# A change to a kernel

A Trainium2 kernel in raw Bass. Each change is traced through the code before it is run; then its result is given, and at the end why.

## The inputs

From the reference program:

~~~python
D_MODEL = 1024
BATCH = 1
SEQ = 2048
DEPTH = 1
D_MIX = D_MODEL
D_A = D_MIX // 4
D_B = D_MIX // 4
D_C = D_MIX // 2
A_HEADS = 4
A_HEAD_DIM = D_A // A_HEADS
SGU_CHUNK = 128
CONV_WIDTH = 31
C_HEADS = 4
C_HEAD_DIM = D_C // C_HEADS
HGRN_CHUNK = 64
LN_EPS = 1e-5
DEEPNORM_ALPHA = (2 * DEPTH) ** 0.25
DEEPNORM_BETA = (8 * DEPTH) ** -0.25
SPLIT_SIZES = (D_A, D_A, D_A, D_B, D_B, D_B, D_C, D_C, D_C, D_C)
D_IN = 3 * D_A + 3 * D_B + 4 * D_C
_first_inputs = first_inputs
_narrow_inputs = first_inputs
D_MIX_2 = D_MODEL
POOL_WINDOWS = (2, 4, 8, 16)
N_POOL_GROUPS = len(POOL_WINDOWS)
POOL_WIDTH = D_MIX_2 // 4
POOL_GROUP = POOL_WIDTH // N_POOL_GROUPS
DIFF_WIDTH = D_MIX_2 // 2
DIFF_HEAD_DIM = 64
DIFF_HEADS = DIFF_WIDTH // (2 * DIFF_HEAD_DIM)
SB_WIDTH = D_MIX_2 - POOL_WIDTH - DIFF_WIDTH
SB_HEAD_DIM = 64
SB_HEADS = SB_WIDTH // SB_HEAD_DIM
D_IN_2 = POOL_WIDTH + 3 * DIFF_WIDTH + 3 * SB_WIDTH
D_FF = -(-(8 * D_MODEL) // (3 * 256)) * 256
Q_BLOCK = 128
def setup_inputs(seed=0):
    out = dict(first_inputs(seed))
    for name, value in second_inputs(seed + 1).items():
        if name != "x":
            out[name + "_2"] = value
    return out
def setup_inputs(seed=0):
    import zlib
    import numpy as np
    out = dict(_drawn_inputs(seed))
    spreads = {}
    factors = {'lam_q2_2': 64.0, 'lam_k2_2': 64.0}
    for name, (base, spread) in spreads.items():
        noise = np.random.default_rng([zlib.crc32(name.encode()), seed]).standard_normal(out[name].shape)
        drawn = base * np.exp(spread * noise) if base else spread * noise
        out[name] = __import__('jax').numpy.asarray(drawn.astype(out[name].dtype))
    for name, factor in factors.items():
        out[name] = (out[name] * factor).astype(out[name].dtype)
    return out
~~~

## The kernel

This version passes the check below. Parts that the changes do not touch are left out, as marked.

~~~python
import itertools
from contextlib import ExitStack
import concourse.bass as bass
from concourse import mybir
import numpy as np
ACT = mybir.ActivationFunctionType
ALU = mybir.AluOpType
AX = mybir.AxisListType
F32 = mybir.dt.float32
F32R = mybir.dt.float32r
BF16 = mybir.dt.bfloat16
I32 = mybir.dt.int32
S, D, T, F = 2048, 1024, 1024, 2816
ALPHA = 2.0 ** 0.25
BIG = 1e30
PAR = {}
_n = 0
for _name, _w in (("conv_w", 62), ("conv_b", 2), ("conv_g", 2), ("conv_bb", 2), ("hg_g", 4), ("hg_lb", 4),
                  ("sgu_g", 2), ("pool_s", 2), ("diff_g", 1), ("sb_g", 1), ("invcnt", 32), ("hmask", 192),
                  ("ident", 128), ("pool_w", 256)):
    PAR[_name] = (_n, _n + _w)
    _n += _w
NPAR = _n
# ... lines 24 to 32 left out
UNITS = ["s0", "s1", "d0", "d1", "d2", "d3"]
LEVELS = (0, 1, 2, 4, 8, 16)
XPOS = [2, 3, 6, 7, 0, 1, 4, 5]
SHARED = {name: sem for sem, names in (
# ... lines 37 to 57 left out
class Tally:
    def __init__(self, make):
        self.make, self.sem, self.value, self.n, self.met, self.counted = make, {}, {}, {}, {}, False
    def up(self, name, *key, by=1):
        sem = SHARED.get(name, name)
        if sem not in self.sem:
            self.sem[sem] = self.make(sem)
        self.n[sem] = self.n.get(sem, 0) + by
        if self.counted:
            assert self.value[name, key] == self.n[sem], (name, key)
        else:
            assert (name, key) not in self.value, (name, key)
            self.value[name, key] = self.n[sem]
        return self.sem[sem], by
    def at(self, name, *key):
        if not self.counted:
            return None, 1
        return self.sem[SHARED.get(name, name)], self.value[name, key]
    def new(self, engine, marks):
        best = {}
        for name, *key in marks if self.counted else ():
            sem = engine, SHARED.get(name, name)
            value = self.value[name, tuple(key)]
            if value > max(best.get(sem, (0,))[0], self.met.get(sem, 0)):
                best[sem] = value, (name, *key)
        self.met.update((sem, value) for sem, (value, _) in best.items())
        return [mark for _, mark in best.values()]
class Counting:
    def then_inc(self, sem, by):
        return self
    def wait_ge(self, sem, value):
        return self
    def _work(self, *a, **k):
        return self
# ... lines 92 to 95 left out
    def __init__(self, ap=None, name=None, free=()):
        self.ap, self.name, self.free = ap, name, free
def take(place):
    while place.free is None:
        yield False
    free, place.free = place.free, None
    return list(free)
def take_all(*places):
    frees = []
    for place in places:
        frees.append((yield from take(place)))
    return frees
def grab(place):
    assert place.free is not None
    free, place.free = place.free, None
    return list(free)
def weave(*threads):
    live = [[g, n] for g, n in threads]
    idle = 0
    while live:
        moved = False
        for it in list(live):
            for _ in range(it[1]):
                try:
# ... lines 120 to 128 left out
def build(nc, xt, xr, w1, wo1, w2, wo2, wgu, wd, rep, par, sgu_t, lam, masks, rows, out):
    ctx = ExitStack()
    sb = lambda name, shape, off, dt=F32: nc.alloc_sbuf_tensor_at(name, [128] + shape, dt, offset=off)
    tally = Tally(lambda name: ctx.enter_context(nc.semaphore("s_" + name)))
    up, at, new = tally.up, tally.at, tally.new
    C0 = 1152
    off = C0
    R0 = C0 + 10752
    def const(name, shape, dt=F32):
        nonlocal off
        made = sb(name, shape, off, dt)
        off += -(-int(np.prod(shape)) * (2 if dt == BF16 else 4) // 32) * 32
        return made
    PT = const("par", [NPAR])
    pc = lambda name, i=0, n=None: PT[:, PAR[name][0] + i:(PAR[name][0] + i + n if n else PAR[name][1])]
    WT = const("sgu_wt", [4, 128])
    BIAS2 = const("bias2", [2, 128])
    IDB = const("identb", [128], BF16)
    MC = const("mask_c", [128], BF16)
    MS = const("mask_s", [128], BF16)
    STATE = const("state", [4, 128])
    CH = const("conv_hist", [2, 30])
    PH = const("pool_hist", [2, 15])
    LB = const("lb", [4])
    OML = const("oml", [4])
    DG = const("dg", [1])
    MHALF = const("mhalf", [1])
    NLAM = const("nlam", [1])
    ST1 = const("st1", [8, 6])
    ST2 = const("st2", [8, 2])
    RS = const("rs", [16])
    SS = const("ss", [16])
    NB = const("nb", [12, 2, 2])
    NBM = const("nbm", [12, 2])
    LS = const("ls", [12, 2])
    RLS = const("rls", [12, 4])
    US = const("us", [2, 16])
    UR = const("ur", [2, 16])
    assert off <= R0, off
    IDF = pc("ident")
    RING = 3
    RH = sb("ring_hi", [RING, 1024], R0, F32R)
    RL = sb("ring_lo", [RING, 1024], R0 + 12288, F32R)
    RAW = sb("ring_raw", [3, 1024], R0 + 24576)
    A0 = R0 + 36864
    B0 = A0 + 65536
    W0 = B0 + 65536
    AH = sb("a_hi", [8, 1024], A0, F32R)
    AL = sb("a_lo", [8, 1024], A0 + 32768, F32R)
    BH = sb("b_hi", [8, 1024], B0, F32R)
    BL = sb("b_lo", [8, 1024], B0 + 32768, F32R)
    IB = [sb(f"ib{i}", [8, 256], W0 + 8192 * i) for i in range(2)]
    FB = [sb(f"fb{i}", [1024], W0 + 16384 + 12288 * i) for i in range(2)]
    QB = [sb(f"qb{i}", [1024], W0 + 20480 + 12288 * i) for i in range(2)]
    GB = [sb(f"gb{i}", [1024], W0 + 24576 + 12288 * i) for i in range(2)]
    KB = sb("kb", [1024], W0 + 40960)
    STL = sb("stl", [8, 32], W0 + 45056)
    GT = sb("gt", [512], W0 + 46080)
    SCT = sb("sct", [8, 128], B0)
    KT = sb("kt", [8, 128], B0 + 4096)
    TB = sb("tb", [1024], B0 + 32768)
    SBUF = sb("sstate", [8, 128], B0 + 32768 + 4096)
    HC = [sb(f"hc{i}", [1054], B0 + 20480 + 4224 * i) for i in range(2)]
    CT = sb("ct", [8, 256], B0 + 32768 + 20480)
    CS = sb("cs", [512], B0 + 32768 + 28672)
    CY = sb("cy", [512], B0 + 32768 + 30720)
    ACC = [sb(f"acc{i}", [1024], B0 + 8192 + 4096 * i) for i in range(2)]
    BG = [sb(f"bg{i}", [1024], B0 + 32768 + 8192 + 4096 * i) for i in range(2)]
    XR = sb("xres", [8, 1024], W0)
    HT1 = [sb(f"htmp{i}", [1024], o) for i, o in enumerate((W0 + 32768, A0, A0 + 32768))]
    REP = [sb(f"rep{i}", [1024], W0 + 36864 + 4096 * i) for i in range(3)]
    SH = [sb(f"sh{i}", [1024], A0 + 8192 + 8192 * i, F32R) for i in range(3)]
    SL = [sb(f"sl{i}", [1024], A0 + 12288 + 8192 * i, F32R) for i in range(3)]
    SLP = [sb(f"sl_p{i}", [1024], A0 + 12288 + 8192 * i) for i in range(3)]
    VST = sb("vst", [2, 8, 128], A0 + 40960)
    PX = [sb(f"px{i}", [1039], A0 + 49152 + 4160 * i) for i in range(3)]
    UB = (W0, B0)
    UK = [sb(f"uk{i}", [2, 2048], UB[i], F32R) for i in range(2)]
    UV = [sb(f"uv{i}", [16, 128], UB[i] + 16384) for i in range(2)]
    UQ = [sb(f"uq{i}", [2, 2, 512], (W0 + 24576, R0)[i], F32R) for i in range(2)]
    ROWS_B = ([sb(f"rowa{i}", [2048], B0 + 24576 + 8192 * i) for i in range(4)],
              [sb(f"rowb{i}", [2048], (B0 + 57344, W0 + 32768, W0 + 40960)[i]) for i in range(3)])
    ROWS_A = ([sb(f"rowc{i}", [1024], B0 + 24576 + 4096 * i) for i in range(6)],
              [sb(f"rowd{i}", [1024], W0 + 32768 + 4096 * i) for i in range(4)])
    UVS = sb("uv_shifted", [16, 128], W0 + 40960)
    ORAW = [sb(f"oraw{i}", [8, 128], R0 + 8192 + 4096 * i) for i in range(2)]
    ATS = [sb(f"ats{i}", [512], R0 + 8192 + 2048 * i) for i in range(8)]
    wo_at = [[W0, W0 + 8192, B0 + 49152, W0 + 24576, W0 + 16384, B0 + 40960, B0 + 24576, B0 + 32768],
             [W0, W0 + 8192, W0 + 24576, W0 + 16384] + [B0 + 24576 + 8192 * i for i in range(4)]]
    WO = [[(sb(f"wo_h{hf}{k}", [1024], o, F32R), sb(f"wo_l{hf}{k}", [1024], o + 4096, F32R))
# ... lines 219 to 222 left out
    AFH = sb("af_hi", [2, 1024], B0 + 24576, F32R)
    AFL = sb("af_lo", [2, 1024], B0 + 32768, F32R)
    WD = [(sb(f"wd_hi{i}", [1024], B0 + 40960 + 8192 * i, F32R), sb(f"wd_lo{i}", [1024], B0 + 45056 + 8192 * i, F32R))
          for i in range(2)]
    TF = [(sb(f"tf_hi{i}", [4, 512], W0 + 16384 * i, F32R), sb(f"tf_lo{i}", [4, 512], W0 + 16384 * i + 8192, F32R))
          for i in range(3)]
    TF.append((sb("tf_hi3", [4, 512], A0 + 49152, F32R), sb("tf_lo3", [4, 512], A0 + 57344, F32R)))
    JUNK = sb("junk", [1024], W0 + 40960)
    FG = sb("fg", [1024], W0 + 45056)
    RHF, RLF = ([sb(f"{n}{i}", [1024], R0 + o + 4096 * i) for i in range(RING)] for n, o in (("rhf", 0), ("rlf", 12288)))
    AHP, ALP = sb("a_hi_p", [8, 1024], A0), sb("a_lo_p", [8, 1024], A0 + 32768)
    AFHP, AFLP = sb("af_hi_p", [2, 1024], B0 + 24576), sb("af_lo_p", [2, 1024], B0 + 32768)
    TFP = [(sb(f"tf_hi_p{i}", [4, 512], W0 + 16384 * i), sb(f"tf_lo_p{i}", [4, 512], W0 + 16384 * i + 8192))
           for i in range(3)]
    TFP.append((sb("tf_hi_p3", [4, 512], A0 + 49152), sb("tf_lo_p3", [4, 512], A0 + 57344)))
    XRAW = [[sb(f"xraw{hf}{i}", [1024], (B0 + 32768, W0)[hf] + 4096 * i) for i in range(8)] for hf in range(2)]
    TMPC = sb("tmpc", [256], W0)
    LAMT = sb("lamt", [4, 64], W0 + 1024)
    ROWT = sb("rowt", [768], W0 + 2048)
    ONES = sb("ones", [128], W0 + 8192)
    RW = sb("rw", [512], W0 + 9216)
    LJ = sb("lj", [64], W0 + 12288)
    SM = sb("sm", [32], W0 + 13312)
    PSALL = ctx.enter_context(nc.psum_tensor("ps", [128, 4096], F32))
    PS = [PSALL[:, 512 * i:512 * i + 512] for i in range(8)]
    x1s = nc.dram_tensor("x1_scr", [16, 128, 1024], F32, kind="Internal").ap()
    ksc = nc.dram_tensor("k_scr", [6, 2, 128, 2048], F32, kind="Internal").ap()
    qsc = nc.dram_tensor("q_scr", [6, 2, 128, 1024], F32, kind="Internal").ap()
    vsc = nc.dram_tensor("v_scr", [6, 128, 16, 128], F32, kind="Internal").ap()
    f32 = lambda ap: ap.bitcast(F32)
    lo_, hi_ = slice(0, 512), slice(512, 1024)
    FORMS = [{"b11": (BH[:, 0:4, lo_], BL[:, 0:4, lo_]), "b21": (BH[:, 4:8, lo_], BL[:, 4:8, lo_]),
# ... lines 255 to 259 left out
    PLAIN = [{"t1": TFP[3], "t2": TFP[0], "t3": TFP[1], "t4": TFP[2]},
             {"t1": (AHP[:, 0:4, hi_], ALP[:, 0:4, hi_]), "t2": TFP[0], "t3": TFP[1], "t4": TFP[2]}]
    PLAN = []
    emit = lambda *step: PLAN.append(step)
    BK = [Place() for _ in range(8)]
    jobs, where = [], {}
    def job(name, src, dst=None, gate=None, eng=("pool", "pool"), raw=None, wide=False, pair=0):
        where[name] = len(jobs)
        jobs.append(dict(name=name, src=src, dst=dst, gate=gate, eng=eng, raw=raw, wide=wide, pair=pair, done=None, forms=[]))
# ... lines 269 to 272 left out
        s.free = None
# ... lines 274 to 295 left out
    def lower():
        while half:
            n = half.pop(0)
            j = jobs[n]
            emit("lower", n)
            j["done"] = ("lo_" + j["eng"][1], n)
            j["raw"].free = [j["done"]]
# ... lines 303 to 357 left out
    def narrow():
        if not wide["back"]:
            z, f = wide["z"], wide["forms"]
            wide["back"] = [(z[2], [wide["u"], wide["v"], wide["raw"]]), (z[0], f[0:2]), (z[1], f[2:4])]
            ptr["ring"] = z[2]
        while wide["back"] and all(s.free is not None for s in wide["back"][0][1]):
            i, part = wide["back"].pop(0)
            ring[i].free = [m for s in part for m in s.free]
        if not wide["back"]:
            wide["forms"] = None
# ... lines 368 to 388 left out
    def getform(name, k, ahead=4):
        n = where[name]
        while len(jobs[n]["forms"]) <= k:
            if not split_next():
                yield False
        for _ in range(ahead):
            if not split_next():
                break
    def get(name, ahead=2):
        n = where[name]
        while ptr["split"] <= n:
            if not split_next():
                yield False
        while ptr["split"] < min(len(jobs), n + ahead + 1):
            if not split_next():
                break
        if jobs[n]["done"] is None:
            lower()
        return jobs[n]
    for hf in range(2):
        nb = 0
        for i, name in enumerate(ORDER1):
            for p in range(2 if name in ("i0", "i1", "av0") else 1):
                job(f"w1{hf}{name}{p}", w1[nb])
                nb += 1
            if i < 2:
                for kp in range(4 if hf == 0 else 8 * i):
                    c, kp = (i, kp) if hf == 0 else divmod(kp, 4)
                    job(f"x{hf}{c}{kp}", xt[hf, c, kp],
                        (AH[:, 2 * kp:2 * kp + 2, 512 * c:512 * c + 512], AL[:, 2 * kp:2 * kp + 2, 512 * c:512 * c + 512]),
                        f"x{hf}", ("act", "dve") + ("later",) * hf, xraw[hf][4 * c + kp])
        for k, row in enumerate(ROWS1):
            job(f"wo1{hf}{k}", wo1[row], (AH[:, k, :], AL[:, k, :]) if k else None, f"wo1{hf}",
                ("act", "dve") if k else ("pool", "pool"))
        nb = 0
        for name in ORDER2:
            for p in range(2 if name[1] == "v" else 1):
                m = [i + 1 for q in PAIRS2 for i in range(2) if q[i] == name]
                job(f"w2{hf}{name}{p}", w2[nb], eng=("act", "dve") if name + str(p) == "dv10" else ("pool", "pool"),
                    pair=m[0] if m else 0, wide=bool(m))
                nb += 1
        for k, row in enumerate(ROWS2):
            job(f"wo2{hf}{k}", wo2[row], tuple(x[:, :] for x in WO[hf][k]), f"wo2{hf}{k}", ("act", "dve"))
        for g in range(11):
            for x in range(2):
                for m in range(2):
                    a, b = (x, m) if g == 0 else (m, x)
                    job(f"gu{hf}{g}{x}{m}", wgu[4 * g + 2 * a + b], pair=m + 1 if g else 0, wide=True)
            for m in range(2):
                job(f"wd{hf}{g}{m}", wd[2 * g + m], (WD[m][0][:, :], WD[m][1][:, :]), f"wd{hf}{g}",
                    ("act", ("pool", "dve")[m], "later") + ("held",) * bool(g), wide=True)
    gates["x0"] = []
    def late(pre):
        for _ in range(12):
            yield True
        emit("late", 0)
        for _ in range(4):
# ... lines 446 to 454 left out
    def plan_first(hf, pre, ydone, begin):
# ... lines 456 to 458 left out
        FREE = begin["b"]
        fbuf, qbuf, gbuf = ([Place(free=begin["w"]), Place(free=begin["w1"])] for _ in range(3))
        fbuf[1].free = begin["w"]
        ibuf = [Place(free=begin["ib"]), Place(free=begin["ib"])]
        gts = Place(free=begin["gt"])
        def feature(*names):
            for c in range(2):
# ... lines 466 to 510 left out
        def dense1():
            for name in ORDER1:
                if name in ("i0", "i1", "av0"):
                    yield from pair(name, ibuf[1 if name == "i1" else 0])
                elif name in ("ag0", "glu0"):
                    yield from feature(name, {"ag0": "ag1", "glu0": "val0"}[name])
                elif name not in ("val0", "ag1"):
                    yield from feature(name)
            gates[f"wo1{hf}"] = [("dense", hf, "ag1", 1)]
            ydone.add("dense")
# ... lines 521 to 648 left out
        def load():
            while state["load"] < len(loads):
                t, when = loads[state["load"]]
                if not can(when) or when == "start" and "joint" not in state:
                    return
                emit("residual", hf, which, t)
                state["load"] += 1
# ... lines 656 to 734 left out
    def plan_forms(hf, x, can1, can2, marks):
        while not can1():
            yield False
        for z in range(2):
            for i in range(7):
                emit("xform", hf, x, z, i)
                if i == 6:
                    marks.add(("t", z))
                yield True
        while not can2():
            yield False
        for z in range(2):
            for i in range(3):
                emit("xform1", hf, x, z, i)
                if i == 2:
                    marks.add(("t1", z))
                if x:
                    yield True
            if x:
                yield True
    def plan_seven(hf, x, name, key, marks, claim, settled, between=None):
        n = where[name]
        P = lambda p: ("wino", hf, *key, p)
        def prod(p, k, b, free):
            wide["step"] += 1
            yield from getform(name, k)
            f = jobs[n]["forms"][k]
            emit("wino", hf, x, key, p, b, free, f, n, k)
            f["slot"].free = [P(p)]
        b0, b1, b2 = ((wide["turn"] + i) % 3 for i in range(3))
        wide["turn"] += 1
        free = yield from take(BK[b0])
# ... lines 767 to 777 left out
        free = yield from take(BK[b1])
        yield from prod("t4", 1, b1, free)
        yield True
        free = yield from take(BK[b2])
# ... lines 782 to 785 left out
        free = yield from take(BK[3])
# ... lines 787 to 791 left out
        free = yield from take(BK[b2])
# ... lines 793 to 800 left out
        free = yield from take(BK[b0])
# ... lines 802 to 806 left out
        free = yield from take(BK[3])
# ... lines 808 to 810 left out
    def plan_second(hf, env):
# ... lines 812 to 818 left out
        def spilled(name, si):
            stage[si].free = [(f"spill_s{si}", hf, name, 1 if name[1] == "q" else 3)]
            env["sp"][name[1], UNITS.index(name[0] + name[2])] = stage[si].free
        def rows_ready(ts):
            while any(t not in env["hT", 1] for t in ts):
                yield False
# ... lines 825 to 873 left out
        def queries_keys(names):
            at_ = {}
            def claim(m):
                si = next(n_stage) % 3
                held = yield from take(stage[si])
                at_[m] = si
                emit("claim", hf, names, m, si, held)
            def settled():
                if names == PAIRS2[-1]:
                    env["free"] = [("wino_c", hf, names, 1, 0)]
            yield from plan_seven(hf, 0, f"w2{hf}{names[1]}0", (names,), env["marks", 0], claim, settled)
            for m, name in enumerate(names):
                emit("spill_qk", hf, name, at_[m], [("wino_lo", hf, names, m, 0), ("wino_lo", hf, names, m, 1)])
                spilled(name, at_[m])
            yield True
        def dense2():
            while ("last", 1) not in env:
                yield False
            for s in stage + [vst, px]:
                s.free = [("proj", hf, 1, 7, 1)]
            yield from feature(ORDER2[0:3])
            yield from pair("sv0", 1)
            yield from feature(["u1"])
            yield from pair("dv0", 6)
            while ("turned", 1) not in env:
                yield False
            for names in PAIRS2:
                yield from queries_keys(names)
            yield from pair("dv1", 1)
            while "pool" not in env:
                yield False
            env["dense2"] = [("dense", hf, "2dv1", 3), ("pool_lo", hf, 1, 1)]
            env["spilled"] = [m for s in stage + [vst] for m in s.free]
        def pool():
            for j in range(2):
                while not until(f"u{j}", 2):
                    yield False
                emit("pool_sum", hf, j)
                for _ in range(3):
                    yield True
                while ("turned", 1) not in env:
                    yield False
                for c in range(2):
                    free = yield from take(BK[6 + c])
                    emit("pool_mix", hf, j, c, free)
                    BK[6 + c].free = [("pool_lo", hf, j, c)]
                    env["mix"][j, c] = ("pool_lo", hf, j, c)
                yield True
                px.free = [("pool_mm", hf, j, 1), ("pool_hist", hf, j), ("pooled", hf, j)]
            env["pool"] = True
        forms = plan_forms(hf, 0, lambda: ("turned", 1) in env, lambda: "pool" in env, env["marks", 0])
        return [(dense2(), 1), (pool(), 1), (forms, 2)]
    def plan_attention(hf, env):
        kbuf, vbuf, uqs = ([Place(), Place()] for _ in range(3))
        for s in kbuf + vbuf + uqs:
            s.free = None
        loaded = set()
        def kv_loader(what, buf):
            while "free" not in env:
                yield False
            buf[0].free = list(env["free"])
            for u in range(6):
                while any((w, u) not in env["sp"] for w in ("qk" if what == "k" else "v")):
# ... lines 937 to 940 left out
                    emit("load_before", hf, u, [("shifted", hf, u - 1)] if u else env["free"])
                loaded.add((what, u))
                yield True
        def q_loader():
            while "free" not in env:
                yield False
            uqs[0].free = list(env["free"])
            for u in range(6):
                for c in range(2):
                    while any((w, u) not in env["sp"] for w in "qk"):
                        yield False
                    free = yield from take(uqs[c])
                    emit("load_q", hf, u, c, free + env["sp"]["q", u])
                    loaded.add(("q", u, c))
                    yield True
        rows_a, rows_b = ROWS_A if hf == 0 else ROWS_B
        NA, NR = len(rows_a), len(rows_b)
        LV = NA - 1
# ... lines 959 to 971 left out
        def scores(st, r, b):
            n = st["n"]
            width = min(8, n - 8 * b) * 128
            nb = -(-width // 512)
            j = -(-cnt["s"] // nb) * nb % 4
            cnt["s"] = j + nb
            free = list(dict.fromkeys(m for z in range(nb) for m in grab(BK[j + z])))
            emit("scores", hf, st, r, b, j, width, free, row_free[0][st["x"] % NA],
                 row_free[1][st["x"] % NR] if st["kind"] == "d" else [],
                 stat.get(st["x"] - 12, []) if b == 0 else [])
            for z in range(nb):
                BK[j + z].free = [("sig_b", hf, st["x"], b) if st["kind"] == "s" else ("smin", hf, st["x"], r, b)]
            t = [("scores", hf, st["x"], r, b)]
            if b == -(-n // 8) - 1 and st["i"] % 4 == 3 and (r == 0 if st["kind"] == "d" else r == 1):
                uqs[st["i"] // 4].free = t
                if st["i"] == 7:
                    kbuf[st["u"] % 2].free = t
                if st["u"] == 5 and st["i"] == 3:
                    gates[f"wo2{hf}{2 if hf else 3}"] = t
                if st["u"] == 4 and st["i"] == 7:
                    for k in range(2 if hf else 3):
                        gates[f"wo2{hf}{k}"] = t
        def score_units(st):
            nblk = -(-st["n"] // 8)
            if st["kind"] == "s":
                return [lambda b=b: scores(st, st["hh"], b) for b in range(nblk)]
            return [lambda r=r, b=b: scores(st, r, b) for r in (1, 0) for b in range(nblk)]
        def combine(st):
            emit("combine", hf, st)
            row_free[1][st["x"] % NR] = [("attn", hf, st["x"])]
        def stick(st):
            emit("stick", hf, st)
        def tbank():
            cnt["b"] += 1
            return 4 + cnt["b"] % 2
        def slot(st):
            n = 8 if st["kind"] == "s" else 6 if st["u"] == 2 else 4
            for _ in range(n):
                si = 8 - n + cnt["t"] % n
                cnt["t"] += 1
                if used.get(("ats", si), 0) is not None:
                    return si
            assert False, "no place for transposed tiles"
# ... lines 1015 to 1072 left out
        def value_units(st):
            def unit(g):
                transposed(st, g)
                if st["kind"] == "s" and st["hh"] == 0 and waiting:
                    valued()
                while len(waiting) > 2:
                    valued()
            return [lambda g=g: unit(g) for g in range(-(-st["n"] // 4))]
        def norm_heads(st, g, b):
            cs = slice(512 * g, 512 * g + 512)
            o, a = AHP[:, st["mt"], cs], ALP[:, st["mt"], cs]
            emit("heads", hf, st, g, b, a)
            BK[b].free = [("heads", hf, st["u"], g)]
            def back():
                tb = tbank()
                emit("back", hf, st, g, tb, grab(BK[tb]), o, a)
                BK[tb].free = [("back_o", hf, st["u"], g)]
                norm(st, g, o, a)
            tail.append((now[0], back))
        def norm(st, g, o, a):
            u, x = st["u"], st["u"] % 2
            emit("o_norm", hf, st, g, o, a, used.get(("us", x, g), []))
            used["us", x, g] = [("o_normed", hf, u, g)]
            def flip():
                b = tbank()
                emit("flip", hf, st, g, o, b, grab(BK[b]))
                BK[b].free = [("mix_lo", hf, u, g)]
                settle.append((now[0] + 1, (st["mt"], g), ("mix_lo", hf, u, g)))
                used["oraw", x, g] = [("flip", hf, u, g)]
            tail.append((now[0] + (3 if st["kind"] == "d" else 6), flip))
        def attend():
# ... lines 1104 to 1108 left out
            emit("attend", hf, fd + env["dense2"])
            kbuf[1].free = vbuf[1].free = [("dense", hf, "2dv1", 3)]
            uqs[1].free = fd
            N = len(steps)
            for x in range(N + LV):
                now[0] = x
                st = steps[x] if x < N else None
                mid = steps[x - 1] if 0 < x <= N else None
                old = steps[x - LV] if x >= LV else None
                if st:
                    while ("k", st["u"]) not in loaded or ("q", st["u"], st["i"] // 4) not in loaded:
                        yield False
                if x == 3:
                    emit("attend", hf, env["spilled"])
                for u in range(2):
                    if st and x == 6 * u:
                        while ("v", u) not in loaded:
                            yield False
                        emit("differences", hf, u)
# ... lines 1128 to 1147 left out
                if x == N - 1:
                    grab(kbuf[1])
                    env["qk"] = True
                if x > N - 9 and ptr["split"] < where[f"gu{hf}000"]:
# ... lines 1152 to 1175 left out
        afree.free = None
# ... lines 1177 to 1197 left out
        def winograd(g, x, between):
            def claim(m):
                if m == x == 0:
                    emit("claim", hf, (g, x), m, None, (yield from take(afree)))
            yield from plan_seven(hf, 1, f"gu{hf}{g}{x}1", (g, x), marks, claim, lambda: None, between)
            yield True
# ... lines 1204 to 1246 left out
        def ready():
            if ("turned", 2) in env:
                if afree.free is None and "begun" not in env:
                    env["begun"] = True
                    afree.free = []
                return True
            return False
# ... lines 1254 to 1263 left out
    for _ in range(11):
        split_next()
    emit("load_small")
    for hf in range(2):
        ydone = set()
        env = {("hT", 1): set(), ("hT", 2): set(), ("marks", 0): set(), ("marks", 1): set(), "sp": {}, "mix": {},
               ("start", 1): [("sgu_lo", hf, 1, 1)], ("start", 2): [("valued", hf, 63, 2 * hf + 1), ("attn", hf, 63)]}
# ... lines 1271 to 1274 left out
            def __contains__(self, key):
                return key in ydone
# ... lines 1277 to 1285 left out
    def tensor(pe):
        def products(o, pairs, begin=True, end=True):
            for i, (ah, al, bh, bl) in enumerate(pairs):
                pe.matmul(o, ah, bh, start=begin and i == 0, stop=False)
                pe.matmul(o, ah, bl, start=False, stop=False)
                last = pe.matmul(o, al, bh, start=False, stop=end and i == len(pairs) - 1)
            return last
        def turn(o, i):
            return pe.transpose(o, i, IDF[0:i.shape[0], 0:i.shape[0]])
        for kind, *a in PLAN:
# ... lines 1296 to 1308 left out
            elif kind == "dense":
# ... lines 1310 to 1312 left out
                XH, XL = (BH, BL) if name[0] == "2" else (AH, AL)
# ... lines 1314 to 1329 left out
            elif kind == "dense2":
                hf, name, tp, s, b, free, b0, b1 = a
                XH, XL = (BH, BL) if name[0] == "2" else (AH, AL)
# ... lines 1333 to 1465 left out
            elif kind == "joint":
                hf, which, k, free, blk, ready = a
                row = (ROWS1 if which == 1 else ROWS2)[k]
                OH, OL = (BH, BL) if which == 1 else (AH, AL)
# ... lines 1470 to 1482 left out
            elif kind == "tile":
                hf, which, t, n, free, ready = a
                rows_ = ROWS1 if which == 1 else ROWS2
                OH, OL = (BH, BL) if which == 1 else (AH, AL)
# ... lines 1487 to 1523 left out
            elif kind == "pool_mix":
# ... lines 1525 to 1528 left out
                for i in range(2):
                    z = slice(64 * i, 64 * i + 64)
                    t = pe.matmul(PS[6 + c][z, :], pc("pool_w")[z, 128 * j + 64 * i:128 * j + 64 * i + 64],
                                  PX[1 + i][z, o[i] + 512 * c:o[i] + 512 * c + 512], start=True, stop=True)
                t.then_inc(*up("pool_mm", hf, j, c))
            elif kind == "scores":
                hf, st, r, b, j, width, free, _, _, _ = a
                n, u, i, K, Q = st["n"], st["u"], st["i"], UK[st["u"] % 2], UQ[st["i"] // 4]
                for mark in new("pe", free):
                    pe.wait_ge(*at(*mark))
                if b == 0 and i % 4 == 0 and r == (1 if st["kind"] == "d" else st["hh"]):
                    if i == 0:
                        for mark in new("pe", [(f"ld_k{u % 2}", hf, u)]):
                            pe.wait_ge(*at(*mark))
                    for z in range(4):
                        for mark in new("pe", [(f"ld_q{i // 4}{z}", hf, u)]):
                            pe.wait_ge(*at(*mark))
                qs = slice(128 * (i % 4), 128 * (i % 4) + 128)
                for c in range(0, width, 512):
                    ww = min(512, width - c)
                    o = PSALL[:, 512 * j + c:512 * j + c + ww]
                    ks = slice(1024 * b + c, 1024 * b + c + ww)
# ... lines 1551 to 1618 left out
    def shaped(j):
        return j["from"].rearrange("p (a b) -> p a b", a=j["hl"][0].shape[1]) if len(j["hl"][0].shape) == 3 else j["from"]
    def quarter(n, k):
        a, b = jobs[n - 1]["from"], jobs[n]["from"]
        return (a[:, lo_], b[:, hi_], a[:, hi_], a[:, lo_], b[:, lo_], b[:, hi_], a[:, hi_])[k]
    def env_free(hf):
        return [("wino_c", hf, PAIRS2[-1], 1, 0)]
    def env_start(hf, which):
        return [("sgu_lo", hf, 1, 1)] if which == 1 else [("valued", hf, 63, 2 * hf + 1), ("attn", hf, 63)]
    def scalar(act):
        copy = lambda o, i, **k: act.activation(o, i, ACT.Copy, **k)
        stage = {}
        for kind, *a in PLAN:
            if kind == "load_small":
                act.dma_start(PT[:, :], par).then_inc(*up("ld_par", by=16))
                act.dma_start(WT[:, :, :], sgu_t.rearrange("p (h t) -> p h t", h=4)).then_inc(*up("ld_sgu", by=16))
                act.dma_start(TMPC[:, :], masks).then_inc(*up("ld_msk", by=16))
                act.dma_start(LAMT[:, :, :], lam.rearrange("p (h t) -> p h t", h=4)).then_inc(*up("ld_lam", by=16))
                act.dma_start(ROWT[0:1, :], rows).then_inc(*up("ld_row", by=16))
            elif kind == "late" and a[0] == 0:
                for mark in new("act", [("late_dve", "s0")]):
# ... lines 1640 to 1765 left out
            elif kind == "conv_fin":
# ... lines 1767 to 1769 left out
                if i + c:
                    for mark in new("act", [("conv_cy", hf, i if c else 0, 1 - c)]):
                        act.wait_ge(*at(*mark))
                act.activation(CS[:, :], PS[3][:, :], ACT.Silu, scale=pc("conv_g", i, 1), bias=pc("conv_bb", i, 1)).then_inc(
                    *up("conv_silu", hf, i, c))
            elif kind == "residual":
# ... lines 1776 to 1783 left out
                else:
# ... lines 1785 to 1790 left out
                    act.dma_start(XR[:, XPOS[t], :] if which == 1 else XR2[t][:, :],
                                  xr[hf * T + 128 * t:hf * T + 128 * t + 128, :] if which == 1 else x1s[8 * hf + t]
                                  ).then_inc(*up(f"ld_res{t}", hf, which, by=16))
            elif kind == "norm_a":
                hf, which, t, held, _ = a
# ... lines 1796 to 1804 left out
            elif kind == "norm_b":
                hf, which, t = a
                if which == 1:
                    for mark in new("act", [("norm_out", hf, t)]):
                        act.wait_ge(*at(*mark))
                    act.dma_start(x1s[8 * hf + t], HT1[t % 3][:, :]).then_inc(*up(f"spill{t}", hf, by=16))
            elif kind == "turn":
                hf, which, t, _ = a
# ... lines 1813 to 1873 left out
                    act.wait_ge(*at(*mark))
                if tp == 0:
                    for mark in new("act", held):
                        act.wait_ge(*at(*mark))
                copy(VST[:, :, 2 * tp:2 * tp + 2, :].rearrange("p u t d -> p t u d"),
                     PS[b][:, :].rearrange("p (t u d) -> p t u d", t=2, u=2)).then_inc(*up("evac", hf, "2" + name, tp))
            elif kind == "pool_mix":
                hf, j, c, _ = a
                for mark in new("act", [("pool_mm", hf, j, c)]):
                    act.wait_ge(*at(*mark))
                if j + c == 0:
                    for mark in new("act", [("spill7", hf)]):
                        act.wait_ge(*at(*mark))
                act.activation(AH[:, j, 512 * c:512 * c + 512], PS[6 + c][:, :], ACT.Copy, scale=pc("pool_s", j, 1)).then_inc(
                    *up("pool_hi", hf, j, c))
            elif kind == "attend":
# ... lines 1890 to 1892 left out
            elif kind == "scores" and a[1]["kind"] == "s":
                hf, st, r, b, j, width, _, free_a, _, _ = a
                src, sl = PSALL[:, 512 * j:512 * j + width], slice(1024 * b, 1024 * b + width)
                for mark in new("act", free_a + [("scores", hf, st["x"], r, b)]):
                    act.wait_ge(*at(*mark))
                act.activation(st["ra"][:, sl], src, ACT.Sigmoid, scale=-0.125).then_inc(*up("sig_b", hf, st["x"], b))
            elif kind == "exp":
                hf, st, r = a
# ... lines 1901 to 1944 left out
            elif kind == "flip":
# ... lines 1946 to 1948 left out
                act.activation(AH[:, st["mt"], 512 * g:512 * g + 512], PS[b][:, :], ACT.Copy,
                               scale=DG[:, 0:1] if st["kind"] == "d" else pc("sb_g")).then_inc(*up("mix_hi", hf, st["u"], g))
            elif kind == "evac_gu":
                hf, m, c, x, b = a
# ... lines 1953 to 1977 left out
    def vector(dve):
# ... lines 1979 to 2017 left out
        def made(x, key, m, c):
            z = slice(512 * c, 512 * c + 512)
            if x == 0:
                return SLP[stage[m]][:, z]
            return (AFHP if key[1] else AFLP)[:, m, z]
        def finish(hf, x, key, m, c):
            z = slice(512 * c, 512 * c + 512)
            if x and key[1]:
                for mark in new("dve", [("wino_c", hf, *key, m, c), ("silu_g", hf, key[0], m, c)]):
                    dve.wait_ge(*at(*mark))
                tt(AFLP[:, m, z], AFLP[:, m, z], AFHP[:, m, z], ALU.mult).then_inc(*up("gu_mul", hf, key[0], m, c))
        def lower(hf, x, key, m, c):
            z = slice(512 * c, 512 * c + 512)
            if x == 0:
                si = stage[m]
                for mark in new("dve", [("wino_hi", hf, *key, m, c)]):
                    dve.wait_ge(*at(*mark))
                tt(SL[si][:, z], SLP[si][:, z], f32(SH[si][:, z]), ALU.subtract).then_inc(*up("wino_lo", hf, *key, m, c))
            elif key[1]:
                for mark in new("dve", [("af_hi", hf, key[0], m, c)]):
                    dve.wait_ge(*at(*mark))
                tt(AFL[:, m, z], AFLP[:, m, z], f32(AFH[:, m, z]), ALU.subtract).then_inc(*up("af_lo", hf, key[0], m, c))
        for kind, *a in PLAN:
            if kind == "late" and a[0] == 0:
# ... lines 2042 to 2046 left out
                times(DG[:, :], pc("diff_g"), 0.8)
                tt(SM[:, 0:4], pc("hg_lb"), pc("hg_lb"), ALU.subtract).then_inc(*up("late_dve", "s0"))
                stt(LJ[:, :], LAMT[:, 0, :], 1.0, LAMT[:, 1, :], ALU.mult, ALU.mult, accum_out=SM[:, 24:25]).then_inc(
                    *up("late_dve", "la"))
# ... lines 2051 to 2153 left out
            elif kind == "hg_fin":
# ... lines 2155 to 2157 left out
                for g in range(2):
                    cs = slice(512 * g, 512 * g + 512)
                    for mark in new("dve", [("hg_back", hf, h, g)]):
                        dve.wait_ge(*at(*mark))
                    stt(TB[:, cs], PS[(7, 4)[g]][:, :], pc("hg_g", h, 1), GB[h % 2][:, cs], ALU.mult, ALU.mult).then_inc(
                        *up("hg_y", hf, h, g))
                for g in range(2):
# ... lines 2165 to 2199 left out
            elif kind == "sgu_mix":
# ... lines 2201 to 2210 left out
                stt(KB[:, cs].rearrange("p (n t) -> p n t", n=4), PS[6 + j][:, :].rearrange("p (n t) -> p n t", n=4),
                    pc("sgu_g", j, 1), BIAS2[:, j, :].unsqueeze(1).to_broadcast([128, 4, 128]), ALU.mult, ALU.add).then_inc(
                    *up("sgu_m", hf, g, j))
                for mark in new("dve", [("gate", hf, f"ag{j}", g), ("sgu_m", hf, g, j)]):
# ... lines 2215 to 2261 left out
            elif kind == "turn":
                hf, which, t, _ = a
                tc = slice(128 * t, 128 * t + 128)
                OH, OL = (BH, BL) if which == 1 else (AH, AL)
# ... lines 2266 to 2438 left out
            elif kind == "pool_mix":
# ... lines 2440 to 2443 left out
                if j + c == 0:
                    for mark in new("dve", [("spill5", hf)]):
                        dve.wait_ge(*at(*mark))
                stt(AL[:, j, cs], PS[6 + c][:, :], pc("pool_s", j, 1), f32(AH[:, j, cs]), ALU.mult, ALU.subtract).then_inc(
                    *up("pool_lo", hf, j, c))
            elif kind == "attend":
# ... lines 2450 to 2535 left out
        def rsqrt(o, i, mul, eps, name, *key):
            pool.tensor_scalar(o, i, mul, eps, op0=ALU.mult, op1=ALU.add).then_inc(*up(name + "_var", *key))
            for mark in new("pool", [(name + "_var", *key)]):
                pool.wait_ge(*at(*mark))
            tt(o, o, MHALF[:, 0:1].to_broadcast([128, i.shape[1]]), ALU.pow).then_inc(*up(name + "_rs", *key))
# ... lines 2541 to 2764 left out
    def sync(sp):
        for kind, *a in PLAN:
            if kind == "load":
                n, = a
                j = jobs[n]
                for mark in new("sp", j["raw_free"]):
                    sp.wait_ge(*at(*mark))
                sp.dma_start(j["from"], j["src"]).then_inc(*up(j["landed"], n, by=16))
            elif kind == "spill_qk":
                hf, name, si, held = a
# ... lines 2775 to 2777 left out
                for x, s in enumerate((SH[si], SL[si])):
                    if name[1] == "q":
                        sp.dma_start(qsc[u, x], f32(s[:, :])).then_inc(*up(f"spill_s{si}", hf, name, x, by=16))
                    else:
                        for r in range(2):
                            sp.dma_start(ksc[u, r, 64 * x:64 * x + 64, hf * T:hf * T + T], f32(s[64 * r:64 * r + 64, :])
                                         ).then_inc(*up(f"spill_s{si}", hf, name, 2 * x + r, by=16))
            elif kind == "spill_v":
                hf, name, u0 = a
                for mark in new("sp", [("evac", hf, "2" + name, 3)]):
                    sp.wait_ge(*at(*mark))
                for u in range(2):
                    sp.dma_start(vsc[u0 + u, :, 8 * hf:8 * hf + 8, :], VST[:, u, :, :]).then_inc(
                        *up(f"spill_v{u}", hf, name, by=16))
            elif kind in ("load_k", "load_v"):
                hf, u, held = a
# ... lines 2794 to 2796 left out
                if kind == "load_k":
                    sp.dma_start(f32(UK[u % 2][:, :, 0:128 * nt]), ksc[u, :, :, 0:128 * nt].rearrange("r p c -> p r c")
                                 ).then_inc(*up(f"ld_k{u % 2}", hf, u, by=16))
                else:
                    sp.dma_start(UV[u % 2][:, 0:nt, :], vsc[u, :, 0:nt, :]).then_inc(*up(f"ld_v{u % 2}", hf, u, by=16))
            elif kind == "load_before":
                hf, u, held = a
# ... lines 2804 to 2806 left out
                for i, (p0, p1) in enumerate(((1, 113), (113, 128))):
                    sp.dma_start(UVS[p0:p1, 0:nt, :], vsc[u, p0 - 1:p1 - 1, 0:nt, :]).then_inc(*up(f"ld_before{i}", hf, u, by=16))
                sp.dma_start(UVS[0:1, 1:nt, :], vsc[u, 127:128, 0:nt - 1, :]).then_inc(*up("ld_before2", hf, u, by=16))
            elif kind == "load_q":
                hf, u, c, held = a
                for mark in new("sp", held):
                    sp.wait_ge(*at(*mark))
                for r in range(2):
                    for z in range(2):
                        sp.dma_start(f32(UQ[c][64 * z:64 * z + 64, r, :, :]), qsc[
                            u, :, 64 * r:64 * r + 64, 512 * c:512 * c + 512].rearrange("h p c -> p h c")).then_inc(
                            *up(f"ld_q{c}{2 * r + z}", hf, u, by=16))
            elif kind == "load_fg":
                hf, = a
                for mark in new("sp", [("wino", hf, 10, 1, "b22")]):
                    sp.wait_ge(*at(*mark))
                sp.dma_start(FG[:, :], rep[4]).then_inc(*up("ld_fg", hf, by=16))
            elif kind == "out":
                hf, t = a
# ... lines 2826 to 2831 left out
                sp.dma_start(out[hf * T + 128 * t:hf * T + 128 * t + 128, :], XR2[t][:, :]).then_inc(
                    *up(f"st_out{t}", hf, by=16))
        for t in range(8):
            for mark in new("sp", [(f"st_out{t}", 1)]):
# ... lines 2836 to 2845 left out
def tiles(w, order, col, pairs):
    out = []
    for name in order:
        c = 128 * (col[name[:-1]] + int(name[-1]) * (2 if name in pairs else 1))
        if name in pairs:
            b = w[:, c:c + 256].reshape(2, 4, 128, 256).transpose(0, 2, 1, 3).reshape(2, 128, 1024)
            out += [b[0], b[1]]
        else:
            out.append(w[:, c:c + 128].reshape(8, 128, 128).transpose(1, 0, 2).reshape(128, 1024))
    return np.ascontiguousarray(np.stack(out))
def layout(i):
# ... lines 2857 to 2863 left out
    a["w2"] = tiles(f(i["w_in_2"])[0], ORDER2, COL2, ("sv0", "dv0", "dv1"))
# ... lines 2865 to 2873 left out
    def put(name, v):
        p[:, PAR[name][0]:PAR[name][1]] = v
# ... lines 2876 to 2893 left out
    put("hmask", np.tile(np.stack(hm, 1).reshape(32, 192), (4, 1)))
# ... lines 2895 to 2907 left out
NAMES = ["xt", "xr", "w1", "wo1", "w2", "wo2", "wgu", "wd", "rep", "par", "sgu_t", "lam", "masks", "rows"]
def kernel(**inputs):
    import concourse.bacc as bacc
    from concourse.bass_utils import run_bass_kernel_spmd
    nc = bacc.Bacc("TRN2", target_bir_lowering=False, num_devices=1, dynamic_dma_scratch_size=1024)
    arrays = layout(inputs)
    args = [nc.dram_tensor(n, arrays[n].shape, mybir.dt.from_np(arrays[n].dtype), kind="ExternalInput").ap()
            for n in NAMES]
    out = nc.dram_tensor("y", (S, D), F32, kind="ExternalOutput").ap()
    build(nc, *args, out)
    r = run_bass_kernel_spmd(nc, [arrays], core_ids=[0])
    return r.results[0]["y"].reshape(1, S, D)
~~~

## The check

Each version is built for the chip and then run in the instruction-level simulator with its race detector on. The run must end, and the outputs must be finite and agree with the reference within bounds. A version can fail by a data race, a semaphore race, a deadlock, NaN or inf, wrong values, a read of memory that it has not written, or a refusal by the build. The simulator fills memory that was never written with NaN and refuses most reads of bytes that still belong to an earlier tile. The race detector takes semaphore waits and drains, with what follows from them, as order. Queue order serves between TensorE's matmuls and transposes, except in the row-tile case below; on another engine it does not order a compute instruction's write after an earlier compute instruction's read, whatever the distance. It also counts as data races, when nothing orders them, two engines on one PSUM bank and 32-partition quadrant, reads included; two matmuls from different row tiles of one tiling mode into one bank and quadrant; and two Pool instructions in which different Q7 cores both read or both write the same 16 partitions, the cores being counted from each operand's start partition. A wait on an engine's compute instruction covers its earlier compute instructions. Most reads of SBUF or PSUM bytes last written under another tensor's name are refused, padding included.

## Change 1, to the kernel above

~~~diff
--- before.py
+++ after.py
@@ -154,6 +154,7 @@
     DG = const("dg", [1])
     MHALF = const("mhalf", [1])
     NLAM = const("nlam", [1])
+    WARM = const("warm", [1])
     ST1 = const("st1", [8, 6])
     ST2 = const("st2", [8, 2])
     RS = const("rs", [16])
@@ -205,7 +206,8 @@
     UB = (W0, B0)
     UK = [sb(f"uk{i}", [2, 2048], UB[i], F32R) for i in range(2)]
     UV = [sb(f"uv{i}", [16, 128], UB[i] + 16384) for i in range(2)]
-    UQ = [sb(f"uq{i}", [2, 2, 512], (W0 + 24576, R0)[i], F32R) for i in range(2)]
+    UQ = [sb(f"uq{i}", [2, 2, 512], (W0 + 24576, R0, W0 + 32768)[i], F32R) for i in range(3)]
+    uq_of = lambda u, c: 2 if u == 0 and c == 1 else c
     ROWS_B = ([sb(f"rowa{i}", [2048], B0 + 24576 + 8192 * i) for i in range(4)],
               [sb(f"rowb{i}", [2048], (B0 + 57344, W0 + 32768, W0 + 40960)[i]) for i in range(3)])
     ROWS_A = ([sb(f"rowc{i}", [1024], B0 + 24576 + 4096 * i) for i in range(6)],
@@ -424,7 +426,7 @@
         for name in ORDER2:
             for p in range(2 if name[1] == "v" else 1):
                 m = [i + 1 for q in PAIRS2 for i in range(2) if q[i] == name]
-                job(f"w2{hf}{name}{p}", w2[nb], eng=("act", "dve") if name + str(p) == "dv10" else ("pool", "pool"),
+                job(f"w2{hf}{name}{p}", w2[nb], eng=("act", "dve") if name + str(p) == "dv11" else ("pool", "pool"),
                     pair=m[0] if m else 0, wide=bool(m))
                 nb += 1
         for k, row in enumerate(ROWS2):
@@ -924,7 +926,7 @@
         forms = plan_forms(hf, 0, lambda: ("turned", 1) in env, lambda: "pool" in env, env["marks", 0])
         return [(dense2(), 1), (pool(), 1), (forms, 2)]
     def plan_attention(hf, env):
-        kbuf, vbuf, uqs = ([Place(), Place()] for _ in range(3))
+        kbuf, vbuf, uqs = ([Place() for _ in range(n)] for n in (2, 2, 3))
         for s in kbuf + vbuf + uqs:
             s.free = None
         loaded = set()
@@ -944,12 +946,12 @@
         def q_loader():
             while "free" not in env:
                 yield False
-            uqs[0].free = list(env["free"])
+            uqs[0].free = uqs[2].free = list(env["free"])
             for u in range(6):
                 for c in range(2):
                     while any((w, u) not in env["sp"] for w in "qk"):
                         yield False
-                    free = yield from take(uqs[c])
+                    free = yield from take(uqs[uq_of(u, c)])
                     emit("load_q", hf, u, c, free + env["sp"]["q", u])
                     loaded.add(("q", u, c))
                     yield True
@@ -983,7 +985,7 @@
                 BK[j + z].free = [("sig_b", hf, st["x"], b) if st["kind"] == "s" else ("smin", hf, st["x"], r, b)]
             t = [("scores", hf, st["x"], r, b)]
             if b == -(-n // 8) - 1 and st["i"] % 4 == 3 and (r == 0 if st["kind"] == "d" else r == 1):
-                uqs[st["i"] // 4].free = t
+                uqs[uq_of(st["u"], st["i"] // 4)].free = t
                 if st["i"] == 7:
                     kbuf[st["u"] % 2].free = t
                 if st["u"] == 5 and st["i"] == 3:
@@ -1118,7 +1120,7 @@
                 if st:
                     while ("k", st["u"]) not in loaded or ("q", st["u"], st["i"] // 4) not in loaded:
                         yield False
-                if x == 3:
+                if x == 8:
                     emit("attend", hf, env["spilled"])
                 for u in range(2):
                     if st and x == 6 * u:
@@ -1533,7 +1535,7 @@
                 t.then_inc(*up("pool_mm", hf, j, c))
             elif kind == "scores":
                 hf, st, r, b, j, width, free, _, _, _ = a
-                n, u, i, K, Q = st["n"], st["u"], st["i"], UK[st["u"] % 2], UQ[st["i"] // 4]
+                n, u, i, K, Q = st["n"], st["u"], st["i"], UK[st["u"] % 2], UQ[uq_of(st["u"], st["i"] // 4)]
                 for mark in new("pe", free):
                     pe.wait_ge(*at(*mark))
                 if b == 0 and i % 4 == 0 and r == (1 if st["kind"] == "d" else st["hh"]):
@@ -1877,6 +1879,8 @@
                         act.wait_ge(*at(*mark))
                 copy(VST[:, :, 2 * tp:2 * tp + 2, :].rearrange("p u t d -> p t u d"),
                      PS[b][:, :].rearrange("p (t u d) -> p t u d", t=2, u=2)).then_inc(*up("evac", hf, "2" + name, tp))
+                if name == "dv1" and tp == 2:
+                    act.activation(WARM[:, :], pc("pool_s", 0, 1), ACT.Sigmoid).then_inc(*up("warm", hf))
             elif kind == "pool_mix":
                 hf, j, c, _ = a
                 for mark in new("act", [("pool_mm", hf, j, c)]):
@@ -2813,7 +2817,7 @@
                     sp.wait_ge(*at(*mark))
                 for r in range(2):
                     for z in range(2):
-                        sp.dma_start(f32(UQ[c][64 * z:64 * z + 64, r, :, :]), qsc[
+                        sp.dma_start(f32(UQ[uq_of(u, c)][64 * z:64 * z + 64, r, :, :]), qsc[
                             u, :, 64 * r:64 * r + 64, 512 * c:512 * c + 512].rearrange("h p c -> p h c")).then_inc(
                             *up(f"ld_q{c}{2 * r + z}", hf, u, by=16))
             elif kind == "load_fg":
~~~

### Trace

1. The hunks in order.
- `WARM`: a new `[1]` constant placed before `ST1`.
- `UQ`: a third tile at `W0 + 32768`, shape [2, 2, 512] F32R, 8192 bytes. `uq_of(u, c)` picks it only for u=0, c=1.
- w2 jobs: the act/dve split moves from `dv10` to `dv11`.
- `uqs` grows to three places, and `uqs[2].free` starts as `env["free"]`.
- `q_loader`, the release in `scores`, the PE read and the `load_q` destination all go through `uq_of`.
- The `attend` emission carrying `env["spilled"]` moves from x=3 to x=8.
- scalar: a Sigmoid into `WARM` after the dv1 evacuation with tp=2, incrementing `warm`.
- The `load_q` semaphore names stay `ld_q{c}{2 * r + z}`.

2. Do the constants still fit below `R0 = C0 + 10752`? The PAR widths sum to 690 floats, 2760 bytes, padded to 2784.
- WT 2048 gives 4832, BIAS2 1024 gives 5856, and three BF16 tiles of 256 give 6624.
- STATE 2048 gives 8672, CH 256 gives 8928, PH 128 gives 9056.
- LB, OML, DG, MHALF and NLAM at 32 each give 9216, and WARM gives 9248.
- ST1 192, ST2 64, RS 64 and SS 64 give 9632; NB 192, NBM 96, LS 96 and RLS 192 give 10208; US and UR at 128 each give 10464.

10464 is at most 10752, so `assert off <= R0` holds.

3. Is the warm activation legal? Input `pc("pool_s", 0, 1)` and output `WARM[:, :]` are both [128, 1] fp32 in SBUF, and Sigmoid is a ScalarE function. The input is written by the `ld_par` DMA on `PT`, long before dv1. Nobody reads `WARM`. Its second write comes in half 1, after many act waits on engines that consumed later act results. The name `warm` may need one more semaphore. The `SHARED` table is left out, so the total cannot be formed, and no printed line shows an overflow.

4. The dv1 engine swap. `job(...)` takes `eng=("act", "dve")` for p=1 now, and the done mark follows from `("lo_" + j["eng"][1], n)`. Producers and waiters both derive from `j["eng"]`. The lines of `split_next` and `pair` are left out; the printed part shows no stale constant.

5. Which bytes does `UQ[2]` cover? W0+32768 to W0+40960. Those are also `tf_hi2`, `rowb1`, `rowd0`, `rowd1`, `qb1`, `gb1`, `HT1[0]` and `REP[0]`. Could the load overwrite `tf_hi2` while a product still reads it? The load waits on `env["free"]`, which is `("wino_c", hf, PAIRS2[-1], 1, 0)`. `load_before` for u=0 already writes `UVS` at W0+40960, which is `tf_lo2`, under the same `env["free"]`. A product reads hi and lo of one form together, so the high half is released with the low half.

6. Can a second-row buffer be written there during unit 0? For an "s" step `scores` passes `[]` for `row_free[1]`. `UVS` also occupies `rowb2` and `rowd2`/`rowd3` while "s" units run, so those rows belong to "d" units. These start at u=2, whose scores follow every u=0 read on PE. No conflict appears in the printed lines.

7. Is x=8 too late for the spill waits? The stage tiles lie in A0+8192 to A0+32768 and `VST` at A0+40960. The printed attention writes into A are `heads` and later steps, for a group of four query blocks. With two heads per block in unit 0, group 0 ends at x=7 and is valued no sooner than LV steps later: 10 in half 1 (LV=3), 12 in half 0 (LV=5). Both exceed 8. The body of `attend` and the step list are partly left out; what is printed agrees with x=8.

8. The three-buffer rotation, hf=0. `q_loader` goes (0,0), (0,1), (1,0), (1,1), and so on.
- (0,0): takes `uqs[0]`, loads `UQ[0]`, increments `ld_q00` to `ld_q03` by 16.
- (0,1): takes `uqs[2]`, loads `UQ[2]`, increments `ld_q10` to `ld_q13` by 16, to value 16.
- (1,0): takes `uqs[0]`, freed by the scores at u=0, i=3, hh=1.
- (1,1): takes `uqs[1]`, loads `UQ[1]`, increments the same `ld_q10` to `ld_q13`, to value 32.

What frees `uqs[1]` for (1,1)? Only `uqs[1].free = fd` at the start of attention. Unit 0's last scores now free `uqs[uq_of(0, 1)]`, which is `uqs[2]`.

9. Is the u=0, c=1 load known to have landed, and its wait passed, when (1,1) is issued? The PE wait for `ld_q1z` of u=0 sits at `i % 4 == 0`, i=4, after the scores of i=3. SP, before (1,0), waits on the i=3 scores. PE had met only `ld_k0` and `ld_q0z` by then. (1,1) adds `fd` and `env["sp"]["q", 1]`, the latter spill marks for unit 1; the former predates the consumption of `UQ[2]`. Neither follows the wait at i=4.

10. Does queue order on SP close it? Both loads go out on SP, yet the Trainium skill's DMA page says completion is not FIFO per issuing engine, and that two DMAs in flight sharing one semaphore can let a wait pass early, since the later one's per-engine increments fill the count. PE's wait for 16 on `ld_q10` can thus be met by a mixture of u=0 and u=1 increments, with part of `UQ[2]` not landed.

11. Did the earlier form close this? Yes: (1,1) took `uqs[1]`, freed by the u=0, i=7 scores, which come after the i=4 wait. Giving (0,1) a separate buffer removed that order while the semaphore name stayed `ld_q{c}`. `SHARED` could only merge names, so it cannot separate these two.

12. Might another SP wait stand in between? (1,1) becomes emittable one turn after (1,0), around x=8 or 9, while `load_k` for u=2 waits on scores at i=7, x=15. The weave details are left out, but no printed SP wait between the two query loads reaches past the i=4 wait. For u=2 and on, (u,1) again waits on the previous unit's i=7 scores, so the exposure is at u=1 in each half.

13. Weighing: space, the warm activation, the placement of `UQ[2]` and the move to x=8 survive on the printed lines. The first expected fault is at the `ld_q1z` wait for unit 0, block 4: increments from unit 1's load are not ordered after it. The unfinished read of `UQ[2]` would be its consequence, so the forecast is a semaphore race.

Verdict before the run: it fails with a semaphore race (chance of passing: 10 in 100).

### Result

The version failed with a semaphore race.

~~~text
SemaphoreRace: SP (I-33257) increments semaphore 191:s_ld_q10 from 16 to 32 and is not ordered after PE (I-5002)'s wait for it >= 16, which can be met by SP (I-33223) (incremented it to 16) and also by this update: on hardware the wait may pass after either.
~~~

## Trying a fix

Steps 9 to 11 found this. In the message, PE I-5002 waits for `s_ld_q10` >= 16, SP I-33223 is unit 0's load into `UQ[2]`, and SP I-33257, 16 to 32, is unit 1's `load_q` with c=1. That load must follow the scores at i=4, and needs no new semaphore.

~~~diff
--- before.py
+++ after.py
@@ -953,4 +953,8 @@
                         yield False
                     free = yield from take(uqs[uq_of(u, c)])
+                    if (u, c) == (1, 1):
+                        while "asked" not in env:
+                            yield False
+                        free += env["asked"]
                     emit("load_q", hf, u, c, free + env["sp"]["q", u])
                     loaded.add(("q", u, c))
@@ -985,4 +989,6 @@
                 BK[j + z].free = [("sig_b", hf, st["x"], b) if st["kind"] == "s" else ("smin", hf, st["x"], r, b)]
             t = [("scores", hf, st["x"], r, b)]
+            if (st["u"], st["i"], b) == (0, 4, 0):
+                env.setdefault("asked", t)
             if b == -(-n // 8) - 1 and st["i"] % 4 == 3 and (r == 0 if st["kind"] == "d" else r == 1):
                 uqs[uq_of(st["u"], st["i"] // 4)].free = t
~~~

PE meets all four `ld_q1z` waits before its first scores at i=4, so an SP wait on those scores orders unit 1's increments after them. The scores stand earlier in `PLAN`, and nothing in unit 0 needs the delayed load, so a deadlock is unlikely. Space and semaphore count are unchanged. Later units already follow the previous unit's i=7 scores. The remaining risk is a second fault in left-out lines, at the x=8 `attend` or under `UQ[2]`. Chance of passing: 82 in 100.

The patched version passed the check.

The pass confirms that waiting on unit 0's first i=4 scores closes the race and, in the simulator, neither deadlocks nor uncovers a second fault; the patched version was not run on a chip. It cures the fault: SP issues the second increment after PE has passed the wait. It gives up issuing unit 1's c=1 load before those scores, and keeps the change's hunks.

## Why change 1 failed

An increment that could satisfy a wait which does not count it must be ordered after that wait, or after the increments that the wait counted. Before the change, the release by unit 0's i=7 scores supplied the order, although it was there to free the buffer. On a chip PE could read unlanded parts of `UQ[2]`; not run.

The trace in hindsight. The forecast was right. Steps 8 and 9 decided it and hold. The semaphore's name in the message also shows that `SHARED` does not rename `ld_q10`; step 11 had said only that `SHARED` could not separate the two loads.

The space sum recounts to 10464 of 10752 bytes, and LV of 5 and 3 gives 12 and 10 as the earliest valuing steps.

Step 12's "around x=8 or 9" rests on the partly hidden weave. Steps 3, 4 and 7 lean on left-out lines (`SHARED`, `split_next`, `pair`, `attend`). The patched version keeps the `WARM` write, the `dv11` swap, the `UQ[2]` placement and x=8, so the check accepts those parts; a chip run is not shown.

To carry over. When an extra buffer is added to a rotation of DMA loads, check that the completion semaphore follows the buffer or that the next load's increment is still ordered after the wait, or after the increments that the wait counted, because the old slot's release may have been the only order between them.
